# A change to a kernel

A Trainium2 kernel in Tile. Each change is traced through the code before it is run; then its result is given, and at the end why.

## The inputs

From the reference program:

~~~python
D_MODEL = 1024
BATCH = 1
SEQ = 2048
DEPTH = 1
N_HEADS = 16
HEAD_DIM = D_MODEL // N_HEADS
N_MIXERS = 2
CHUNK = 64
LEFT_CHUNKS = 8
BAND = (LEFT_CHUNKS + 1) * CHUNK
REL_CLIP = 128
N_REL = (CHUNK - 1) + REL_CLIP + 1
Q_BLOCK = 128
D_FF = int(math.ceil(D_MODEL * 8 / 3 / 256) * 256)
N_A_LAYERS = (DEPTH + N_MIXERS - 1) // N_MIXERS
RMS_EPS = 1e-6
kernel_name = "hybrid_chunkattn_stickbreak_trunk"
_drawn_inputs = setup_inputs
def setup_inputs(seed: int = 0) -> dict:
    key = jax.random.key(seed)
    ks = jax.random.split(key, 12)
    d, f = D_MODEL, D_FF
    nrm = lambda k, shape, fan: jax.random.normal(k, shape, jnp.float32) * (fan ** -0.5)
    gain = lambda k: 1.0 + 0.02 * jax.random.normal(k, (DEPTH, d), jnp.float32)
    return {
        "x": jax.random.normal(ks[0], (BATCH, SEQ, d), jnp.float32),
        "g_pre_mix": gain(ks[1]),
        "g_post_mix": gain(ks[2]),
        "w_qkv": nrm(ks[3], (DEPTH, d, 3 * d), d),
        "w_o": nrm(ks[4], (DEPTH, d, d), d),
        "rel_bias": 0.5 * jax.random.normal(ks[5], (N_A_LAYERS, N_HEADS, N_REL), jnp.float32),
        "g_pre_ffn": gain(ks[6]),
        "g_post_ffn": gain(ks[7]),
        "w_gate": nrm(ks[8], (DEPTH, d, f), d),
        "w_up": nrm(ks[9], (DEPTH, d, f), d),
        "w_down": nrm(ks[10], (DEPTH, f, d), f),
    }
def setup_inputs(seed=0):
    import zlib
    import numpy as np
    out = dict(_drawn_inputs(seed))
    spreads = {}
    factors = {'g_post_mix': 3.414, 'g_pre_ffn': 3.305, 'g_post_ffn': 4.957}
    for name, (base, spread) in spreads.items():
        noise = np.random.default_rng([zlib.crc32(name.encode()), seed]).standard_normal(out[name].shape)
        drawn = base * np.exp(spread * noise) if base else spread * noise
        out[name] = __import__('jax').numpy.asarray(drawn.astype(out[name].dtype))
    for name, factor in factors.items():
        out[name] = (out[name] * factor).astype(out[name].dtype)
    return out
~~~

## The kernel

This version passes the check below. Parts that the changes do not touch are left out, as marked.

~~~python
from collections import deque
from contextlib import ExitStack
import concourse.bass as bass
import concourse.tile as tile
from concourse import mybir
from concourse._compat import with_exitstack
from concourse.masks import make_identity
F32 = mybir.dt.float32
F32R = mybir.dt.float32r
I32 = mybir.dt.int32
AF = mybir.ActivationFunctionType
ALU = mybir.AluOpType
PSUM = bass.MemoryType.PSUM
DRAM = bass.MemoryType.DRAM
P = 128
D = 1024
SEQ = 2048
# ... lines 18 to 20 left out
KT = D // P
HALF = 512
GROUP = 2 * HALF
NG = SEQ // GROUP
NQ = SEQ // HALF
# ... lines 26 to 32 left out
BLOCKS = ("B11", "B21", "T1", "T2", "B22", "T3", "T4")
FACTOR = {"B11": "A11", "B21": "A12", "T1": "S1", "T2": "S2", "B22": "S4", "T3": "S3", "T4": "A22"}
BLOCK_AT = {"A11": 0, "A21": 1, "A22": 2, "A12": 3}
C512 = 0.216
# ... lines 37 to 50 left out
):
    nc = tc.nc
    pe, act, dve, pool = nc.tensor, nc.scalar, nc.vector, nc.gpsimd
    last_sp, last_pool = [None], [None]
    class sp:
        @staticmethod
        def dma_start(dst, src):
            last_sp[0] = nc.sync.dma_start(dst, src)
    const = ctx.enter_context(tc.tile_pool(name="const", bufs=1))
    dram = ctx.enter_context(tc.tile_pool(name="dram", bufs=1, space=DRAM))
    wp = ctx.enter_context(tc.tile_pool(name="wp", bufs=2))
    hp = ctx.enter_context(tc.tile_pool(name="hp", bufs=2))
    xp = ctx.enter_context(tc.tile_pool(name="xp", bufs=2))
    ps = ctx.enter_context(tc.tile_pool(name="ps", bufs=2, space=PSUM))
    ident = const.tile([P, P], F32, name="ident")
    make_identity(nc, ident)
    neg_half = const.tile([P, 1], F32, name="neg_half")
    dve.memset(neg_half, -0.5)
    ones = const.tile([P, 1], F32, name="ones")
    dve.memset(ones, 1.0)
    gt = const.tile([P, 4, KT], F32, name="gt")
    sp.dma_start(gt, gains)
    PRE_MIX, POST_MIX, PRE_FFN, POST_FFN = range(4)
    x1_d = [dram.tile([P, KT, HALF], F32, name=f"x1_{i}") for i in range(2 * NG)]
    q_d = [[dram.tile([P, 2, HALF], F32, name=f"q_{p}_{n}") for p in range(NPAIR)] for n in range(NQ)]
    k_d = [[dram.tile([P, 2, HALF], F32, name=f"k_{p}_{n}") for p in range(NPAIR)] for n in range(NQ)]
    v_d = [dram.tile([P, 4, D], F32, name=f"v_{n}") for n in range(NQ)]
# ... lines 78 to 83 stand in the diff
    def bias_rows():
        ext = phase["fp"].tile([P, 1024], F32, tag="w4", name="ext", bufs=phase["w4"])[0:NH, 0:EXT]
        dve.memset(ext, 0.0)
        sp.dma_start(ext[:, 64 : 64 + N_REL], rel_bias)
        dve.tensor_copy(
            ext[:, 64 + N_REL :],
# ... lines 90 to 96 stand in the diff
            self = super().__new__(cls, (t[:, 0, :], t[:, 1, :]))
            self.both = t
            return self
    def w_tile(name):
        t = wp.tile([P, 2, 1024], F32R, tag="w", name=f"w_{name}", bufs=4)
        return Parts(t)
    def split_part(hi, lo, raw):
        act.activation(hi, raw, AF.Copy)
        dve.tensor_tensor(lo, raw, hi.bitcast(F32), op=ALU.subtract)
    raws = []
    def fetch():
        n = len(raws)
        if n == len(plan):
# ... lines 110 to 121 stand in the diff
        n = len(ready) - (c > 0)
        if n == len(raws):
            return
        if c == 0:
            ready.append([w_tile(f"{n}_{i}") for i in range(2)])
        split_part(*ready[n][c], raws[n][c])
    taken = [0]
    class Slab:
        def __init__(self, tiles):
            self.tiles = tiles
        def part(self, which, k, c):
            n = (k % 4) * 256
            return self.tiles[k // 4][which][:, n + c.start : n + c.stop]
        def hi(self, k, c=slice(0, 256)):
            return self.part(0, k, c)
        def lo(self, k, c=slice(0, 256)):
            return self.part(1, k, c)
    def take():
        n = taken[0]
        taken[0] += 1
        if len(raws) == n:
            fetch()
        if len(ready) == n:
            part_split(0)
            part_split(1)
        fetch()
        return Slab(ready[n])
    def dense_bank(n):
        if "psf" in phase and n % 2:
            return bank("mm")
        return ps.tile([P, HALF], F32, tag="mm", name="mm")
    def products(pt, a_hi, a_lo, b_hi, b_lo, first, last, go_on=False):
        pe.matmul(pt, a_hi, b_hi, start=first, stop=False, skip_group_check=go_on)
        pe.matmul(pt, a_hi, b_lo, start=False, stop=False, skip_group_check=go_on)
        pe.matmul(pt, a_lo, b_hi, start=False, stop=last, skip_group_check=go_on)
    later = deque()
    credit = [0.0]
    def tick(w):
        credit[0] += w
        while later and credit[0] >= later[0][0]:
            cost, step = later.popleft()
            credit[0] -= cost
            step()
        if not later:
            credit[0] = 0.0
# ... lines 167 to 169 left out
    def behind(w, n, lag, load, use):
        def one(k):
            def go():
                if k < n:
                    load(k)
                if k >= lag:
                    use(k - lag)
            return w * n / (n + lag), go
        return [one(k) for k in range(n + lag)]
    def pause(w):
        return [(w, lambda: None)]
    turn = [0]
    def scratch(name):
        n = turn[0] % (4 + phase.get("tmp", 0))
        turn[0] += 1
        if n >= 4:
            return phase["fp"].tile([P, HALF], F32, tag="tmp", name=name, bufs=phase["tmp"])
# ... lines 187 to 189 left out
    def io(name):
        return xp.tile([P, HALF], F32, tag="io", name=name, bufs=3)
    def row_tile(tag, name):
        return phase["fp" if "fp" in phase else "ap"].tile([P, HALF], F32, tag=tag, name=name, bufs=1)
    def nrm_tile(name):
        return row_tile("nrm", name)
    def add_square(src, total, first, eng=dve, sq=None):
# ... lines 197 to 203 left out
    def rstd_steps(total, dst, wait=8.0, keep=None, bank=None, extra=None, then=None):
        nb = total.shape[-1] // P
        bank = bank or norm_bank
        r = {}
        def by_token():
            pt = bank("pssq")
            for b in range(nb):
                terms = [total] if extra is None else [total, extra]
# ... lines 212 to 220 left out
        def back():
# ... lines 222 to 225 left out
        return [(1.0, by_token)] + pause(wait) + [(1.0, back)]
# ... lines 227 to 249 left out
        steps = [parts] + [lambda: None] * 3 + [added, lambda: None, guess]
# ... lines 251 to 257 left out
        return ps.tile([P, 4, P], F32, tag="mm", name=name)
    def spread(r, dst, bank=norm_bank):
        act.activation(dst, transposed(r, dst.shape[-1] // P, bank), AF.Copy)
    def transposed(r, nb, bank):
        pt = bank("prs")
# ... lines 263 to 265 left out
    def split(hi, lo, src, eng=dve):
        act.activation(hi, src, AF.Copy)
        eng.tensor_tensor(lo, src, hi.bitcast(F32), op=ALU.subtract)
    def hb_tile(n, dtype=F32R, shape=(2, 4, HALF)):
        n_ht[0] += 1
        pool_ = hp if n < 4 else phase["fp"]
        return pool_.tile([P, *shape], dtype, tag=f"hb{n}", name=f"hb{n}_{n_ht[0]}", bufs=1)
    class Cols:
        def __init__(self, slots):
            self.tiles = [hb_tile(n) for n in slots]
        def hi(self, k, c=slice(0, HALF)):
            return self.tiles[k // 4][:, 0, k % 4, c]
        def lo(self, k, c=slice(0, HALF)):
            return self.tiles[k // 4][:, 1, k % 4, c]
    class Post:
        def __init__(self, y, total, gain, res, dst):
            self.y, self.total, self.gain, self.res, self.dst = y, total, gain, res, dst
# ... lines 283 to 295 left out
    SEQ_OF = (1, 0, 2, 3)
    phase = {}
    ats, values, osums = {}, {}, {}
# ... lines 299 to 323 left out
    def emit_qk(n, p, which, src, t=None):
        scale = (0.125, 1.0)[which]
        if t is None:
            t = narrow("t")
        dve.tensor_tensor(t, src, rows_of[n], op=ALU.mult)
        hi, lo = ((emit_room.pop(0) if emit_room else narrow(m)).bitcast(F32R) for m in ("hi", "lo"))
        act.activation(hi, t, AF.Copy, scale=scale)
        dve.scalar_tensor_tensor(lo, t, scale, hi.bitcast(F32), op0=ALU.mult, op1=ALU.subtract)
        for a, part in enumerate((hi, lo)):
# ... lines 333 to 343 left out
    def later_banks():
        stack_s.close()
        phase["pss"] = stack_s.enter_context(tc.tile_pool(name="pss1", bufs=2, space=PSUM, reuse_waits="tile"))
        st_of[:] = [phase["pss"].tile([P, 3 * HALF], F32, name="st", bufs=1)] * 2
        ring.append(phase["pss"].tile([P, HALF], F32, name="tt2", bufs=1))
    class Attend:
        def __init__(self, n, p):
            self.n, self.p = n, p
            self.prev = n > 0
            self.alone = n == SEQ_OF[0]
            self.sc = {}
            self.rest = []
            self.pT = None
        def bank(self, name):
            if self.alone and name != "t5":
                return ps.tile([P, HALF], F32, tag="mm", name="tt")
            if self.alone:
                return ring[0]
            turn_of[0] += 1
            return ring[turn_of[0] % 3]
        def load(self, begin=False):
# ... lines 365 to 393 left out
        def blocks(self, ib):
# ... lines 395 to 397 left out
        def scores(self, ib):
            ap = phase["ap"]
            q, kk = self.q, self.kk
            cols = slice(ib * P, ib * P + P)
# ... lines 402 to 415 left out
            rows = ap.tile([P, 8], F32, tag="rows", name="rows", bufs=4)
# ... lines 417 to 433 left out
        def scaled(self):
            ib, rows, n = self.open
# ... lines 436 to 443 left out
        def transposed(self, ib):
# ... lines 445 to 447 left out
            cols = slice(ib * P, ib * P + P)
            sc = [self.sc.pop((ib, h)) for h in range(2)]
            blocks = self.blocks(ib)
            for h in range(2):
                part = blocks[:4]
# ... lines 453 to 455 left out
                dst = self.pT[:, h, 0 : len(part), cols]
# ... lines 457 to 462 left out
            if self.prev:
                self.rest.append((sc, blocks[4], ib))
        def fifth(self):
            if len(self.rest) < 2:
                return
            tt = self.bank("t5").rearrange("p (h t b) -> p h t b", h=2, t=2)
            for t, (sc, (r, b), ib) in enumerate(self.rest):
                for h in range(2):
                    pe.transpose(tt[:, h, t, :], sc[h][:, b * P : b * P + P], ident)
            cols = slice(self.rest[0][2] * P, self.rest[1][2] * P + P)
            self.rest = []
            with tc.high_priority(offset=400):
                act.activation(self.pT[:, :, 4, cols].rearrange("p h (t b) -> p h t b", t=2), tt, AF.Copy)
        def output(self):
            n, p = self.n, self.p
            v = values[n, p // 2]
            terms = [(0, 4, 0, HALF)]
            for r in range(1, 5 if self.prev else 4):
                if self.prev:
                    terms.append((r, r - 1, 0, r * P))
                if r < 4:
                    terms.append((r, 4 + r, r * P, HALF))
            po = ring[1] if self.alone else self.bank("po")
            for m, (r, kb, c0, c1) in enumerate(terms):
                for h in range(2):
                    c = (p % 2) * P + h * 64
                    pe.matmul(
# ... lines 490 to 511 stand in the diff
                for k in range(KT):
                    products(pt, w.hi(k, c), w.lo(k, c), src.hi(k), src.lo(k), k == 0, k == KT - 1)
                    yield 3 * C512
                    if k == 3 and len(ready) == taken[0] and dt % 2:
                        part_split(0)
                    elif k == KT - 2 and dt % 2 and len(ready) > taken[0]:
                        part_split(1)
                t = io("y")
# ... lines 520 to 525 stand in the diff
            self.slot = dict(zip(("B21", "B22", "T3", "T4", "B11", "T1", "T2"), slots))
            self.r = [const.tile([P, 4], F32, tag="hr", name="hr", bufs=8) for _ in range(2)]
            self.t, self.raw, self.done = {}, {}, set()
        def sums(self, w, on_all=False, which=range(2)):
            steps = []
            if on_all:
                self.rows = []
            for t in which:
                c = {}
                def load(k, t=t, c=c):
                    c[k] = io("sum") if on_all else narrow("sum")
                    sp.dma_start(c[k], self.src[t][:, k, :])
                def use(k, c=c):
                    if k == 0 and on_all:
                        self.total = phase["fp"].tile([P, HALF], F32, tag="tot", name="row", bufs=2)
                        self.rows.append(self.total)
                    elif k == 0:
                        self.total = nrm_tile("total")
                    here = c.pop(k)
                    add_square(here, self.total, k == 0, sq=None if on_all else here)
                steps += behind(w, KT, 2 if on_all else 1, load, use)
                if on_all:
                    steps.append((0.0, lambda t=t: later.extendleft(reversed(root_steps(self.rows[t], 1.5)))))
                    continue
                steps.append((8.0, lambda t=t: rstd_steps(self.total, None, keep=self.r[t])[0][1]()))
            return steps
        def spreads(self):
            self.rows = []
            def one(t):
                row = phase["fp"].tile([P, HALF], F32, tag="tot", name="row", bufs=2)
                self.rows.append(row)
                spread(self.r[t], row)
            return [(1.0, lambda t=t: one(t)) for t in range(2)]
# ... lines 559 to 564 left out
        def put(self, name, k, src, scale=None):
            if name not in self.t:
                self.t[name] = hb_tile(self.slot[name])
            hi, lo = (self.t[name][:, n, k, :] for n in range(2))
            if scale is None:
                split(hi, lo, src)
                return
            act.activation(hi, src, AF.Copy, scale=scale)
            dve.scalar_tensor_tensor(lo, src, scale, hi.bitcast(F32), op0=ALU.mult, op1=ALU.subtract)
        def build(self, part, w, prep, lazy=False):
# ... lines 575 to 582 left out
            def at(name, half, k):
# ... lines 584 to 608 left out
            def t1(k):
                a, b = at("T3", 1, k), at("T3", 0, k)
                prep(1, k, b)
                dve.tensor_tensor(a, a, b, op=ALU.subtract)
                self.put("T1", k, a, gain(k))
# ... lines 614 to 638 left out
            one = {"B11": b11, "B21": b21, "T1": t1, "T2": t2, "B22": b22, "T3": t3_, "T4": t4_}[part]
            def step(k):
                one(k)
                if k == 3:
                    self.done.add(part)
# ... lines 644 to 651 left out
        def all(self, w):
            steps, c = [], {}
            def load(k):
                c[k] = [io("b11"), io("b12"), io("b22"), narrow("b21")]
                each(self.column, k)
            def each(go, k):
                for dst, t, kk in zip(c[k], (0, 1, 1, 0), (k, k, k + 4, k + 4)):
                    go(dst, t, kk)
            def one(k):
                each(self.norm, k)
                b11, b12, b22, b21 = c[k]
                for name, src in (("B11", b11), ("B22", b22), ("B21", b21)):
                    self.put(name, k, src)
            def two(k):
                b11, b12, b22, b21 = c[k]
                t3 = narrow("t3")
                dve.tensor_tensor(t3, b12, b22, op=ALU.subtract)
                dve.tensor_tensor(b12, b11, b12, op=ALU.subtract)
                self.put("T3", k, t3)
                self.put("T1", k, b12)
            def three(k):
                b11, b12, b22, b21 = c.pop(k)
                dve.tensor_tensor(b22, b22, b12, op=ALU.add)
                dve.tensor_tensor(b21, b21, b22, op=ALU.subtract)
                self.put("T2", k, b22)
                self.put("T4", k, b21)
            for k in range(4):
                steps += [(w, lambda k=k, f=f: f(k)) for f in (load, one, two, three)]
            return steps
    NC = NF // 2
    def down_at(c):
# ... lines 683 to 705 stand in the diff
        def ahead(self, u):
            items, loaded, made = self.items, self.loaded, self.made
            while len(loaded) < len(items) and len(loaded) <= u + items[len(loaded)][2]:
                loaded.append(items[len(loaded)][0]())
            while len(made) < len(loaded) and len(made) <= u + items[len(made)][3]:
                made.append(items[len(made)][1](loaded[len(made)]))
        def take(self):
            self.ahead(self.used)
            self.used += 1
            return self.made[self.used - 1]
    sums_d = {}
    def stored_items(src, key, ahead=None):
        def load(n):
            a = FACTOR[n]
            t = phase["fp"].tile([P, 1024], F32, tag="w4", name="raw4", bufs=phase["w4"])
            sp.dma_start(t, src[BLOCK_AT[a]] if a in BLOCK_AT else sums_d[key][a])
            return t
        def make(n, t):
            w = w_tile(f"w{key}_{n}")
            split_part(*w, t)
            return w
        ahead = ahead or {}
        return [(lambda n=n: load(n), lambda t, n=n: make(n, t), *ahead.get(n, (6, 3))) for n in BLOCKS]
    def block_items(src, key, early=True, ahead=None):
        r = {}
        sums_d[key] = {a: dram.tile([P, 1024], F32, name=f"s_{key}_{a}") for a in ("S1", "S2", "S3", "S4")}
        def fetch_(names):
            for a in names:
                r[a] = phase["fp"].tile([P, 1024], F32, tag="w4", name="raw4", bufs=phase["w4"])
                sp.dma_start(r[a], src[BLOCK_AT[a]])
        def sum_(name, to, a, b, op=ALU.add):
            dve.tensor_tensor(r[to], r[a], r[b], op=op)
            last_pool[0] = pool.dma_start(sums_d[key][name], r[to])
        def make(n):
# ... lines 740 to 742 left out
            done = BLOCKS.index(n) - (not early)
# ... lines 744 to 751 left out
        at = {"B11": ("A11", "A12"), "B21": ("A21", "A22")}
        if not early:
            at = {"B11": ("A11",), "B21": ("A12",), "T1": ("A21", "A22")}
        ahead = ahead or {}
# ... lines 756 to 758 left out
    def v_items(g):
        ahead = [{n: (8, 2 + h) for n in BLOCKS} for h in range(2)]
# ... lines 761 to 765 left out
    def down_stream(g, n, c):
        a = FACTOR[n]
        def load():
            raw, cols = narrow("raw_d"), narrow("raw_a")
            sp.dma_start(raw, w_d[BLOCK_AT[a], c] if a in BLOCK_AT else sum_d[a][c])
            sp.dma_start(cols, a_d[g][n][:, c, :])
            return raw, cols
        def make(got):
            raw, cols = got
            hi, lo = (t[:, :HALF] for t in w_tile(f"d{g}_{n}_{c}"))
            split_part(hi, lo, raw)
            t = phase["fp"].tile([P, 2, HALF], F32R, tag="w4", name="a", bufs=phase["w4"])
            split(t[:, 0, :], t[:, 1, :], cols)
            return hi, lo, t
        return load, make, 4, 3
    def bank(name):
        return phase["psf"].tile([P, HALF], F32, tag="pd", name=name, bufs=6)
    def gate_up(g, b):
        big = xp.tile([P, 10, HALF], F32, tag="big", name="terms", bufs=1)
        def product(pts, name, first, after):
            if b.raw:
                b.need(name)
            hi, lo = back.take()
# ... lines 789 to 799 left out
        for c in range(NC):
            p1, p5, u2 = ([big[:, 3 * n + c % 2, :], big[:, 3 * n + 2, :]] for n in range(3))
            t = {}
            if (g, c) == (0, 0):
                p1 = [narrow("p1") for _ in range(2)]
            def copy(pts, dst):
                return lambda i: act.activation(dst[i], pts[i], AF.Copy)
            def put(n):
                sp.dma_start(a_d[g][n][:, c, :], t[n])
# ... lines 809 to 859 left out
    def down(g, store, between=lambda n: None):
        end = g == NG - 1
        p = xp.tile([P, 10, HALF], F32, tag="big", name="terms", bufs=1)
        p1, p5 = ([p[:, 4 * n + d, :] for d in range(4)] for n in range(2))
# ... lines 864 to 866 left out
                bank("pd") if d < 2 or not late else ps.tile([P, HALF], F32, tag="mm", name="pd")
                for d in range(4)
            ]
        def product(pts, first, after, parts=(whole,), tail=2):
# ... lines 871 to 894 left out
        def copy(pts, to):
            return lambda d, _: act.activation(to[d], pts[d], AF.Copy)
        def add(a, b_, op=ALU.add):
            return lambda dst: dve.tensor_tensor(dst, a, b_, op=op)
# ... lines 899 to 937 left out
    class Late:
        def __init__(self, y, gain, res, dst, n=None):
            self.y, self.gain, self.res, self.dst, self.n = y, gain, res, dst, n
        def sums(self, w):
            c = {}
            def load(dt):
                c[dt] = io("y")
                sp.dma_start(c[dt], self.y[:, dt, :])
            def use(dt):
                if dt == 0:
                    self.total = nrm_tile("total")
                add_square(c.pop(dt), self.total, dt == 0)
            return behind(w, KT, 2, load, use)
        def rstd(self, wait):
            return [(0.0, lambda: later.extendleft(reversed(root_steps(self.total, wait))))]
        def rows(self, wait):
            def go():
                self.total = osums[self.n]
                later.extendleft(reversed(rstd_steps(self.total, self.total, wait)))
            return [(0.0, go)]
        def write(self, w, eng=dve, lag=2):
            c = {}
            def load(dt):
                c[dt] = y, res = narrow("y"), io("res")
                sp.dma_start(y, self.y[:, dt, :])
                sp.dma_start(res, self.res[:, dt, :])
# ... lines 964 to 974 left out
        for at, some in steps:
# ... lines 976 to 980 left out
        for at, f in placed:
# ... lines 982 to 986 left out
        p1, z = ([big[:, 4 * n + m, :] for m in range(4)] for n in range(2))
        def put(n, m, u, a, b_, op=ALU.add, eng=act):
            t = narrow("v")
            dve.tensor_tensor(t, a, b_, op=op)
            emit_v(n, m, u, t, eng)
# ... lines 992 to 1021 left out
    def queries_keys(g, b, big, after, during=lambda name, m: None):
# ... lines 1023 to 1040 left out
            def copy(pts, dst):
                return lambda i: act.activation(dst[i], pts[i], AF.Copy)
# ... lines 1043 to 1054 left out
                    pb.extend(ps.tile([P, HALF], F32, tag="mm", name="pb") for _ in range(2))
# ... lines 1056 to 1072 left out
    def project():
        warm = ps.tile([P, HALF], F32, tag="mm", name="warm")
        for _ in range(20):
# ... lines 1076 to 1080 left out
        def build(g, part, w=0.0):
# ... lines 1082 to 1085 left out
        def roots_by_tokens(n, w, back, small=False):
# ... lines 1087 to 1089 left out
            def load(b):
                if b == 0:
                    c["sum"] = const.tile([P, 8], F32, tag="ssq", name="ssq", bufs=2)
                c[b] = io("xt") if small else phase["fp"].tile([P, D], F32, tag="w4", name="xt", bufs=phase["w4"])
                sp.dma_start(c[b], xt[4 * n + b // cuts][:, b % cuts * width : b % cuts * width + width])
# ... lines 1095 to 1107 left out
                    rows_of[n] = phase["fp"].tile([P, HALF], F32, tag="tot", name="row", bufs=2)
# ... lines 1109 to 1123 left out
        for k, (_, f) in enumerate(build(0, "B11")):
# ... lines 1125 to 1134 left out
        for g in range(NG):
# ... lines 1136 to 1141 left out
            def after(name, g=g):
                if g + 1 == NG:
                    if name == "T1":
                        jobs[0].load(True)
                    elif name == "B22":
                        open_attention()
                    elif name == "T3":
                        flat = hb_tile(0, F32).rearrange("d s a c -> d (s a c)")
                        emit_room.extend(flat[:, HALF * m : HALF * m + HALF] for m in range(4))
                    return
                if name == "B11":
                    now(build(1, "L11") + build(1, "L12"))
                elif name == "B21":
                    now(build(1, "L21") + build(1, "L22"))
                elif name == "T1":
                    later.extend(timed((0.5, build(1, "B11", 1.8))))
                elif name == "T4":
                    later.extend(timed(
                        (0.5, build(1, "B21", 2.2)), (11.0, build(1, "T1", 2.5)), (24.0, build(1, "T2", 4.0)),
                        (42.0, build(1, "B22", 2.5)), (53.0, build(1, "T4", 2.5)), (64.0, build(1, "T3", 2.0)),
                    ))
            def during(name, m, g=g):
                t = {("T3", 3): 0, ("T3", 7): 1, ("T4", 3): 2}.get((name, m))
                if g + 1 == NG and t is not None:
                    jobs[0].scores(t)
                    if t < AHEAD - 1:
                        jobs[0].scaled()
            yield from queries_keys(g, groups[g], big, after, during)
    def ffn():
        for g in range(NG):
            i = 2 * g
# ... lines 1173 to 1180 stand in the diff
            yield from gate_up(g, blocks[g])
            drain()
            if g == 0:
                halves = [Late(y_d[t], POST_FFN, x1_d[i + t], out[i + t]) for t in range(2)]
                later.extend(blocks[1].all(12.0))
                def spill(t, dt, here, put):
                    dst = narrow("y")
                    put(dst)
                    sp.dma_start(y_d[t][:, dt, :], dst)
                yield from down(g, spill)
                drain()
                continue
            N = HALF // 2
            y = [hb_tile(4 + t, F32, (KT, HALF)) for t in range(2)]
            res = [hb_tile((6, 0)[t], F32, (KT, HALF)) for t in range(2)]
            total, begun, last_sq, rows_ = [], set(), {}, [None, None]
            for t in range(2):
                sp.dma_start(res[t], x1_d[i + t])
                total.append(phase["fp"].tile([P, HALF], F32, tag="tot", name="total", bufs=2))
            def keep(t, dt, here, put):
                put(y[t][:, dt, here])
                if t == 0 and dt == KT - 1:
                    last_sq[here.start] = narrow("sq")[:, : here.stop - here.start]
                    act.activation(last_sq[here.start], y[t][:, dt, here], AF.Square)
                else:
                    add_square(y[t][:, dt, here], total[t][:, here], t not in begun)
# ... lines 1207 to 1210 left out
            def finish(r, here, n):
                w = here.stop - here.start
                r = r.rearrange("p (o t) -> p o t", o=1).to_broadcast([P, 2, w])
                def one(k, eng):
                    a, b_ = (v[:, k : k + 2, here] for v in (y[0], res[0]))
                    dve.tensor_tensor(a, a, r, op=ALU.mult)
                    eng.tensor_tensor(b_, b_, a, op=ALU.add)
                    sp.dma_start(out[i][:, k : k + 2, here], b_)
                return [lambda k=k: one(k, pool if k < KT - 2 * n else dve) for k in range(0, KT, 2)]
            def roots(here, then):
                return rstd_steps(
                    total[0][:, here], None, 3.0, extra=last_sq[here.start], then=then,
                    bank=lambda name: bank(name).rearrange("p (a b) -> p a b", a=4),
                )
            def ended(n):
                if n == 0:
                    post = Post([y[1][:, dt, :] for dt in range(KT)], total[1], POST_FFN, res[1], out[i + 1])
                    later.extend(pause(6.0) + rstd_steps(post.total, post.total, 5.0) + post.finish(2.0, 2))
                    return
                drain()
                first, second = slice(0, N), slice(N, HALF)
                def hold(m):
                    return lambda r: rows_.__setitem__(m, r)
                if n == 1:
                    later.extend(pause(1.0) + roots(first, hold(0)))
                    return
                def end():
                    for step in finish(rows_[0], first, 3):
                        step()
                    for step in finish(rows_[1], second, 2):
                        step()
                later.extend(roots(second, hold(1)) + [(0.0, end)])
            yield from down(g, keep, ended)
            drain()
    def open_ffn(n):
        phase["w4"], phase["tmp"] = ((8, 3), (6, 5))[n]
# ... lines 1247 to 1253 stand in the diff
    for g in range(NG):
        items.extend(v_items(g))
# ... lines 1256 to 1262 stand in the diff
    back = Stream(items)
    stack_a, stack_s, stack_f = ExitStack(), ExitStack(), [ExitStack(), ExitStack()]
    ctx.enter_context(tc.manual_schedule(engines={mybir.EngineType.PE}))
    jobs = [Attend(n, p) for n in SEQ_OF for p in range(NPAIR)]
    AHEAD = 3
    def open_attention():
        drain()
        stack_f[0].close()
        phase.clear()
        phase["ap"] = stack_a.enter_context(tc.tile_pool(name="ap", bufs=2, reuse_waits="tile"))
        phase["psa"] = stack_a.enter_context(tc.tile_pool(name="psa", bufs=2, space=PSUM, reuse_waits="tile"))
        phase["pss"] = stack_s.enter_context(tc.tile_pool(name="pss0", bufs=2, space=PSUM, reuse_waits="tile"))
        first_banks()
        with tc.high_priority(offset=300):
            jobs[1].load()
    open_ffn(0)
    sums_, done = weight_sums(), 0.0
    for c in project():
        tick(c / (3 * C512))
        done += c / (3 * C512)
        if 350.0 < done and done % 8.0 < 1.0:
            next(sums_, None)
    drain()
    lates = [Late(o_d[n], POST_MIX, x[n], x1_d[n], n) for n in range(NQ)]
    work, owed, left = iter(()), [0.0], [0.0]
    def fill(t):
        owed[0] += t
        while owed[0] > 0:
            c = next(work, None)
            if c is None:
                owed[0] = 0.0
                return
            left[0] -= c
            owed[0] -= c
            tick(c / (3 * C512))
    slots = 4 * len(jobs)
    per = slots // NQ
    def ahead(t):
        if t == per:
            later_banks()
        if t < slots:
# ... lines 1304 to 1309 stand in the diff
            fill(0.5 * share)
            low = jobs[t // 4 - 1].output()
            if t % per == 0:
                low()
                low = lambda: None
                n = t // per - 1
# ... lines 1316 to 1321 stand in the diff
                    later.extend(blocks[0].sums(2.0, which=[SEQ_OF[n - 1]]))
        if t == 16:
            fetch()
# ... lines 1325 to 1330 stand in the diff
            jobs[(t + AHEAD - 1) // 4].scaled()
        ahead(t + AHEAD)
        if t > 0 and t % 4 == 0:
            low()
        fill(share if t % 4 < 3 else 0.5 * share)
# ... lines 1336 to 1355 stand in the diff
    ))
    done = 0.0
    for c in ffn():
        tick(c / (3 * C512))
        done += c / (3 * C512)
        if 40.0 < done and done % 8.0 < 1.0:
            next(sums_, None)
    drain()
    stack_f[1].close()
_INS = ["x", "xt", "gains", "w_qk", "w_v", "w_o", "rel_bias", "w_gu", "w_d"]
def _layout(inputs):
    import numpy as np
    a = {k: np.asarray(v) for k, v in inputs.items()}
    def rows(w):
        return np.transpose(w.reshape(-1, P, w.shape[1]), (1, 0, 2))
    wqkv, wo, wg, wu, wd = (rows(a[n][0]) for n in ("w_qkv", "w_o", "w_gate", "w_up", "w_down"))
    def blocks(a, b):
# ... lines 1373 to 1401 left out
def kernel(**inputs):
# ... lines 1403 to 1406 left out
    arrays, args = {}, []
    laid = _layout(inputs)
    for name in _INS:
        v = np.ascontiguousarray(laid[name])
        arrays[f"in_{name}"] = v
        args.append(nc.dram_tensor(f"in_{name}", v.shape, mybir.dt.from_np(v.dtype), kind="ExternalInput").ap())
# ... lines 1413 to 1418 left out
~~~

## The check

Each version is built for the chip and then run in the instruction-level simulator with its race detector on. The run must end, and the outputs must be finite and agree with the reference within bounds. A version can fail by a data race, a semaphore race, a deadlock, NaN or inf, wrong values, a read of memory that it has not written, or a refusal by the build. The simulator fills memory that was never written with NaN and refuses most reads of bytes that still belong to an earlier tile. Tile gives a tile its slot at its first write; tiles of one tag take their slots in the order in which the code first writes them, while other ready work may be reordered; a deadlock over slots is found when the kernel is built.

## Change 1, to the kernel above

~~~diff
--- before.py
+++ after.py
@@ -78,6 +78,9 @@
     o_d = [dram.tile([P, KT, HALF], F32, name=f"o_{n}") for n in range(NQ)]
     y_d = [dram.tile([P, KT, HALF], F32, name=f"y_{i}") for i in range(2)]
     a_d = [{n: dram.tile([P, NF // 2, HALF], F32, name=f"a{n}_{g}") for n in BLOCKS} for g in range(NG)]
+    at_d = dram.tile([P, KT, HALF], F32, name="at")
+    p1_d = dram.tile([P, 4, HALF], F32, name="p1")
+    sum_o = {n: [dram.tile([P, 1024], F32, name=f"o_{n}_{c}") for c in range(2)] for n in ("S1", "S2", "S3", "S4")}
     sum_d = {n: dram.tile([NF // 2, P, HALF], F32, name=f"d_{n}") for n in ("S1", "S2", "S3", "S4")}
     n_ht = [0]
     ext_d = dram.tile([NH, EXT], F32, name="ext_d")
@@ -90,7 +93,9 @@
             ext[:, 63 + N_REL : 64 + N_REL].to_broadcast([NH, EXT - 64 - N_REL]),
         )
         sp.dma_start(ext_d, ext)
-    plan = [w_o[c] for c in range(4)] * NQ
+    halves_of = [w_o[c][:, n : n + 1024] for c in range(4) for n in (0, 1024)]
+    o_at = {n: [halves_of[i], halves_of[i + 2]] for n, i in (("A11", 0), ("A12", 1), ("A21", 4), ("A22", 5))}
+    plan = [halves_of[2 * c : 2 * c + 2] for c in range(4)] * (NQ - 2) + [o_at["A11"], o_at["A12"], sum_o["S1"]]
     ready = []
     class Parts(tuple):
         def __new__(cls, t):
@@ -110,12 +115,11 @@
             return
         parts = []
         for c in range(2):
-            here = slice(c * 1024, c * 1024 + 1024)
             if "fp" in phase:
                 part = phase["fp"].tile([P, 1024], F32, tag="w4", name=f"raw_{n}_{c}", bufs=phase["w4"])
             else:
                 part = phase["ap"].tile([P, 1024], F32, tag="raw", name=f"raw_{n}_{c}", bufs=2)
-            sp.dma_start(part, plan[n][:, here])
+            sp.dma_start(part, plan[n][c])
             parts.append(part)
         raws.append(parts)
     def part_split(c):
@@ -490,22 +494,29 @@
                         po[heads[h], c0:c1], v[:, kb, c : c + 64], self.pT[:, h, r, c0:c1],
                         start=m == 0, stop=m == len(terms) - 1,
                     )
+            if n == SEQ_OF[-1]:
+                if p == 0:
+                    ats[n] = hb_tile(2, F32, (KT, HALF))
+                with tc.high_priority(offset=400):
+                    act.activation(ats[n][:, p, :], po, AF.Copy)
+                return lambda: None
             if p == 0:
                 ats[n] = Cols(((0, 1), (2, 3))[SEQ_OF.index(n) % 2])
             with tc.high_priority(offset=400):
                 act.activation(ats[n].hi(p), po, AF.Copy)
+            if n == SEQ_OF[-2]:
+                t = io("at")
+                act.activation(t, po, AF.Copy)
+                sp.dma_start(at_d[:, p, :], t)
             def low():
                 with tc.high_priority(offset=400):
                     dve.tensor_tensor(ats[n].lo(p), po, ats[n].hi(p).bitcast(F32), op=ALU.subtract)
             return low
     def o_quarter(n):
         src = ats[n]
-        last = n == SEQ_OF[-1]
         osums[n] = row_tile("osum", f"osum_{n}") if SEQ_OF.index(n) % 2 else const.tile([P, HALF], F32, name=f"osum_{n}", tag="osum", bufs=1)
         for d2 in range(KT // 2):
             w = take()
-            if last and d2 == KT // 2 - 1:
-                back.ahead(-2)
             for dt in (2 * d2, 2 * d2 + 1):
                 pt = dense_bank(dt)
                 c = slice((dt % 2) * P, (dt % 2) * P + P)
@@ -520,6 +531,134 @@
                 act.activation(t, pt, AF.Copy)
                 sp.dma_start(o_d[n][:, dt, :], t)
                 add_square(pt, osums[n], dt == 0)
+    def o_first(src):
+        for half in range(2):
+            w = take()
+            for d in range(4):
+                pt = dense_bank(d)
+                if half:
+                    p1 = io("p1")
+                    sp.dma_start(p1, p1_d[:, d, :])
+                for k in range(4):
+                    hi, lo = w.tiles[d // 2]
+                    c = slice(k * 256 + d % 2 * P, k * 256 + d % 2 * P + P)
+                    products(pt, hi[:, c], lo[:, c], src.hi(4 * half + k), src.lo(4 * half + k), k == 0, k == 3)
+                    yield 3 * C512
+                    if (d, k) == (2, 3):
+                        part_split(0)
+                    elif (d, k) == (3, 2):
+                        part_split(1)
+                if half:
+                    dve.tensor_tensor(p1, p1, pt, op=ALU.add)
+                    sp.dma_start(o_d[SEQ_OF[-2]][:, d, :], p1)
+                else:
+                    t = io("y")
+                    act.activation(t, pt, AF.Copy)
+                    sp.dma_start(p1_d[:, d, :], t)
+    class Columns:
+        def __init__(self):
+            self.at2 = hb_tile(3, F32, (KT, HALF))
+            self.at3 = None
+            self.t = {}
+        def load(self, half):
+            here = slice(4 * half, 4 * half + 4)
+            sp.dma_start(self.at2[:, here, :], at_d[:, here, :])
+        def t1(self, k):
+            dve.tensor_tensor(self.at2[:, k, :], ats[SEQ_OF[-1]][:, k, :], self.at2[:, k, :], op=ALU.subtract)
+        def others(self, k, which=range(3)):
+            at2, at3 = self.at2, ats[SEQ_OF[-1]]
+            if 0 in which:
+                dve.tensor_tensor(at2[:, k, :], at3[:, 4 + k, :], at2[:, k, :], op=ALU.subtract)
+            if 1 in which:
+                dve.tensor_tensor(at2[:, 4 + k, :], at2[:, 4 + k, :], at2[:, k, :], op=ALU.subtract)
+            if 2 in which:
+                dve.tensor_tensor(at3[:, k, :], at3[:, k, :], at3[:, 4 + k, :], op=ALU.subtract)
+        def put(self, name, k):
+            slot, src, at, sign = {
+                "T1": (0, self.at2, k, 1), "T2": (1, self.at2, k, 1), "T4": (6, self.at2, 4 + k, 1),
+                "T3": (4, ats[SEQ_OF[-1]], k, 1), "B22": (5, ats[SEQ_OF[-1]], 4 + k, -1),
+            }[name]
+            if name not in self.t:
+                self.t[name] = hb_tile(slot)
+            hi, lo = (self.t[name][:, n, k, :] for n in range(2))
+            if sign > 0:
+                split(hi, lo, src[:, at, :])
+                return
+            act.activation(hi, src[:, at, :], AF.Copy, scale=-1.0)
+            dve.scalar_tensor_tensor(lo, src[:, at, :], -1.0, hi.bitcast(F32), op0=ALU.mult, op1=ALU.subtract)
+    def o_items():
+        def load(src):
+            t = phase["fp"].tile([P, 1024], F32, tag="w4", name="raw4", bufs=phase["w4"])
+            sp.dma_start(t, src)
+            return t
+        def make(name, t):
+            w = w_tile(f"o_{name}")
+            split_part(*w, t)
+            return w
+        return [
+            (lambda src=src: load(src), lambda t, n=n, c=c: make(f"{n}_{c}", t), 6, 3)
+            for n, both in (("S2", sum_o["S2"]), ("S3", sum_o["S3"]), ("S4", sum_o["S4"]), ("A22", o_at["A22"]))
+            for c, src in enumerate(both)
+        ]
+    def o_rest(cols):
+        first, second = SEQ_OF[-2:]
+        banks_y = [bank("pd") for _ in range(2)] + [ps.tile([P, HALF], F32, tag="mm", name="pd") for _ in range(2)]
+        banks_x = [bank("pd") for _ in range(4)]
+        terms = {}
+        def product(pts, name, begin, slab, after):
+            b = cols.t[name]
+            for d in range(4):
+                if d % 2 == 0:
+                    hi, lo = slab[d // 2] if slab else back.take()
+                elif slab and d == 3:
+                    back.ahead(-2)
+                for k in range(4):
+                    c = slice(k * 256 + d % 2 * P, k * 256 + d % 2 * P + P)
+                    products(
+                        pts[d], hi[:, c], lo[:, c], b[:, 0, k, :], b[:, 1, k, :],
+                        begin and k == 0, k == 3, not begin,
+                    )
+                    yield 3 * C512
+                after(d)
+        def one(d):
+            return terms["one"][:, d, :]
+        def two(d):
+            return terms["one"][:, 4 + d, :]
+        def three(d):
+            return terms["two"][:, d, :]
+        def store(n, dt, t):
+            sp.dma_start(o_d[n][:, dt, :], t)
+        def begin():
+            terms["one"] = hb_tile(3, F32, (KT, HALF))
+            sp.dma_start(terms["one"][:, 0:4, :], p1_d)
+        def second_terms():
+            terms["two"] = hb_tile(2, F32, (KT, HALF))
+        def after_t2(d):
+            dve.tensor_tensor(two(d), one(d), banks_x[d], op=ALU.subtract)
+        def after_t3(d):
+            dve.tensor_tensor(three(d), banks_x[d], one(d), op=ALU.subtract)
+            dve.tensor_tensor(three(d), three(d), banks_y[d], op=ALU.add)
+            store(second, 4 + d, three(d))
+        def after_b22(d):
+            dve.tensor_tensor(two(d), two(d), banks_y[d], op=ALU.subtract)
+            store(second, d, two(d))
+        def after_t4(d):
+            dve.tensor_tensor(one(d), banks_x[d], one(d), op=ALU.subtract)
+            store(first, 4 + d, one(d))
+        def put(name):
+            return [(1.0, lambda k=k: cols.put(name, k)) for k in range(4)]
+        later.extend(
+            put("T2") + put("T4") + [(0.0, begin)] + put("T3") + put("B22") + [(0.0, second_terms)]
+        )
+        slab = take().tiles
+        back.ahead(-4)
+        yield from product(banks_y, "T1", True, slab, lambda d: None)
+        while "two" not in terms:
+            later.popleft()[1]()
+        yield from product(banks_x, "T2", True, None, after_t2)
+        yield from product(banks_x, "T3", False, None, after_t3)
+        yield from product(banks_y, "B22", False, None, after_b22)
+        yield from product(banks_x, "T4", False, None, after_t4)
     class Blocks:
         def __init__(self, src, gain, slots):
             self.src, self.gain = src, gain
@@ -683,23 +822,25 @@
         return {n: w_d[BLOCK_AT[n], c] for n in BLOCK_AT}, {n: sum_d[n][c] for n in sum_d}
     units = [down_at(c) for c in range(NC)]
     def weight_sums():
-        def long(t):
-            return t.rearrange("(a b) c -> a (b c)", b=2)
-        def copy(to, a):
+        def long(t, wide):
+            return t.rearrange("(a b) c -> a (b c)", b=2) if wide else t
+        def copy(to, a, wide):
             with tc.issue_after(last_sp[0].ins):
-                last_sp[0] = nc.sync.dma_start(long(to), long(a), max_dma_last_dim=8192)
-        def add(to, a):
+                last_sp[0] = nc.sync.dma_start(long(to, wide), long(a, wide), max_dma_last_dim=8192)
+        def add(to, a, wide):
             with tc.issue_after(last_pool[0].ins):
-                pool.dma_start(long(to), long(a), accum_op=ALU.add, max_dma_last_dim=8192)
-        steps = [[] for _ in range(4 * len(units) + 16)]
-        for u, (src, dst) in enumerate(units):
+                pool.dma_start(long(to, wide), long(a, wide), accum_op=ALU.add, max_dma_last_dim=8192)
+        both = [({n: o_at[n][c] for n in o_at}, {n: sum_o[n][c] for n in sum_o}) for c in range(2)]
+        steps = [[] for _ in range(4 * len(units) + 24)]
+        for u, (src, dst) in enumerate(both + units):
             at = 8 * (u // 2) + u % 2
+            wide = u >= 2
             for n, (to, a) in enumerate((("S1", "A21"), ("S3", "A11"), ("S2", "A11"), ("S4", "A12"))):
-                steps[at + 2 * n].append((copy, dst[to], src[a]))
+                steps[at + 2 * n].append((copy, dst[to], src[a], wide))
             for n, to, a in ((2, "S1", src["A22"]), (4, "S2", dst["S1"]), (5, "S3", src["A21"]), (7, "S4", dst["S2"])):
-                steps[at + 2 * n].append((add, dst[to], a))
+                steps[at + 2 * n].append((add, dst[to], a, wide))
         for step in steps:
-            yield [f(to, a) for f, to, a in step]
+            yield [f(*args) for f, *args in step]
     class Stream:
         def __init__(self, items):
             self.items, self.loaded, self.made, self.used = items, [], [], 0
@@ -1173,8 +1314,8 @@
             if g == 0:
                 later.extend(pause(12.0))
                 for n in (NQ - 2, NQ - 1):
-                    later.extend(lates[n].rows(5.0) + lates[n].write(12.0))
-                later.extend(pause(24.0) + blocks[1].sums(10.0, True))
+                    later.extend(lates[n].sums(5.0) + lates[n].rstd(1.5) + lates[n].write(10.0))
+                later.extend(pause(16.0) + blocks[1].sums(10.0, True))
             else:
                 for late in halves:
                     later.extend(late.sums(10.0) + late.rstd(1.5) + late.write(14.0))
@@ -1247,7 +1388,7 @@
         phase["fp"] = stack_f[n].enter_context(tc.tile_pool(name=f"fp{n}", bufs=2, reuse_waits="tile"))
         phase["psf"] = stack_f[n].enter_context(tc.tile_pool(name=f"psf{n}", bufs=2, space=PSUM, reuse_waits="tile"))
     blocks = [
-        Blocks([x1_d[2 * g + t] for t in range(2)], PRE_FFN, ((0, 3, 5, 4, 6, 1, 2), (0, 1, 2, 3, 4, 5, 6))[g])
+        Blocks([x1_d[2 * g + t] for t in range(2)], PRE_FFN, ((5, 3, 0, 1, 4, 2, 6), (5, 2, 6, 3, 1, 0, 4))[g])
         for g in range(NG)
     ]
     front, items = None, []
@@ -1256,7 +1397,7 @@
         for c in range(NPAIR // 2):
             ahead = {"B11": (6, 2), "T1": (6, 2)} if c == 0 else None
             items.extend(stored_items(w_qk[c], f"q{c}", ahead) if g else block_items(w_qk[c], f"q{c}", True, ahead))
-    front, items = Stream(items), []
+    front, items = Stream(items), o_items()
     for g in range(NG):
         items.extend(i for c in range(NC) for i in (stored_items if g else block_items)(w_gu[c], f"g{c}"))
         items.extend(down_stream(g, n, c) for n in down_order(g) for c in range(NC))
@@ -1304,6 +1445,7 @@
             jobs[t // 4].scores(t % 4)
             if t % 4 == 3 and t // 4 + 2 < len(jobs):
                 jobs[t // 4 + 2].load()
+    cols = None
     for t in range(slots):
         share = left[0] / max(per - t % per - 1, 1)
         if t > 0 and t % 4 == 0:
@@ -1316,6 +1458,10 @@
                 fill(1e9)
                 drain()
                 work, left[0] = o_quarter(SEQ_OF[n]), KT * KT * 3 * C512
+                if n == NQ - 2:
+                    work, left[0] = o_first(ats[SEQ_OF[n]]), left[0] / 2
+                    cols = Columns()
+                    cols.load(0)
                 if n > 0:
                     late = lates[SEQ_OF[n - 1]]
                     later.extend(pause(5.0) + late.rows(4.0) + late.write(3.0, pool, 1))
@@ -1325,6 +1471,19 @@
         elif t in (20, 22):
             part_split(t // 2 - 10)
         job = jobs[t // 4]
+        if cols is not None:
+            s = t % per
+            if s == 6:
+                cols.load(1)
+            if s in (5, 9, 13, 17):
+                cols.t1(s // 4 - 1)
+            elif s in (18, 19, 22, 23):
+                cols.put("T1", (18, 19, 22, 23).index(s))
+            elif s in (21, 25, 29):
+                cols.others(s // 4 - 5, (0,))
+            elif s in (26, 27, 30):
+                cols.others((26, 27, 30).index(s), (1, 2))
+            tick(1.0)
         job.transposed(t % 4)
         job.fifth()
         if t + AHEAD - 1 < slots:
@@ -1336,20 +1495,23 @@
     jobs[-1].output()()
     fill(1e9)
     drain()
+    cols.others(3)
     stack_s.close()
     stack_a.close()
     phase.clear()
     open_ffn(1)
     first = lambda part, w: blocks[0].build(part, w, lambda t, k, x_: blocks[0].norm(x_, t, k))
-    for part in ("L11", "L21", "L12", "L22"):
-        first(part, 0.0)[0][1]()
-        if part == "L11":
-            fetch()
-    later.extend(blocks[0].spreads() + timed(
-        (3.0, first("B11", 2.5)), (15.0, first("B21", 2.5)), (28.0, first("T1", 4.0))
-    ))
-    for c in o_quarter(NQ - 1):
+    for w, step in blocks[0].spreads():
+        step()
+    work, done = o_rest(cols), 0.0
+    for c in work:
+        if done == 0.0:
+            later.extend(timed(
+                (2.0, first("L11", 0.0)), (2.0, first("L12", 0.0)), (18.0, first("L21", 0.0)), (18.0, first("L22", 0.0)),
+                (33.0, first("B11", 2.5)), (49.0, first("B21", 2.5)), (58.0, first("T1", 2.0)),
+            ))
         tick(c / (3 * C512))
+        done += 1.0
     drain()
     later.extend(timed(
         (0.5, first("T2", 3.0)), (13.0, first("B22", 2.0)), (22.0, first("T4", 2.0)), (31.0, first("T3", 1.0)),
~~~

### Trace

1. The hunks, in order.
 - New DRAM tiles `at_d`, `p1_d`, `sum_o`. `plan` shrinks to 8 + 3 entries; `fetch` loads `plan[n][c]`.
 - `output`: chunk 3 goes whole into `hb2`; chunk 2 also goes to `at_d` through `io`.
 - `o_first`, `Columns`, `o_items`, `o_rest` are new: tags `hb0`–`hb6`, `w`, `w4`, `io`, banks `pd` and `mm`.
 - `weight_sums` gains two units and a `wide` flag.
 - `ffn` takes `sums`/`rstd` in place of `rows`.
 - `Blocks` slots are permuted; `back` begins with `o_items()`.
 - The attention loop drives `Columns`; the tail runs `o_rest`, with `L11`…`T1` timed.

2. Weight blocks. `halves_of` has index 2c + half. A11 = [0],[2] (outputs 0–511, k 0–3), A12 = [1],[3], A21 = [4],[6], A22 = [5],[7]. The column index `k * 256 + d % 2 * P` in tile `d // 2` matches the old `Slab.part` reading for k < 4.

3. Do the signs combine? Sums are plain adds: S1=A21+A22, S2=A11+S1, S3=A11+A21, S4=A12+S2. Columns: T1=B12−B11, T2=B22−T1, T4=B21−T2, T3=B12−B22, B22 negated.
 - `three` = S2T2+S3T3−A11B11+S1T1. B22 gets S2−S3=A22; B12 gets −S2+S3+S1=A21; B11 gets S2−A11−S1=0. Right for C22.
 - `two` = P1−S2T2−S1T1+S4B22 gives A11B12+A12B22.
 - `one` = S2T2+S3T3+A22T4−P1: B11 gets S2−A22−A11=A21, B21 gets A22, the others 0.
 The stores `store(second, 4 + d…)`, `store(second, d…)` and `store(first, 4 + d…)` agree, and `o_first` writes rows 0–3 of the first chunk.

4. Who writes `sum_o` before its reads? Units 0 and 1 have copies at steps 0–7 and adds at 4,5 (S1), 8,9 (S2), 10,11 (S3), 14,15 (S4). `project` is about 672 triples; from 350 on, one step per 8 gives about 40 steps. All 16 are traced before attention. The last unit, u=12, ends at 48+14=62, below 4·11+24=68. The remaining steps finish near triple 270 of the FFN, ahead of `down`. The accumulating DMAs depend on DRAM tiles that Tile tracks.

5. Slabs. Two `o_quarter` calls take 0–7, `o_first` takes 8 and 9, `o_rest` takes 10. `take` for slab 9 fetches raw 10; `part_split` at (2,3) and (3,2) of half 1 makes ready[10]. Two slabs of two tiles fill the four `w` slots, and the slot pair being refilled belongs to a slab already finished. Then `fetch` returns at `n == len(plan)`.

6. Attention loop: slots=128, per=32. At t=96, `fill(1e9)` and `drain()` finish the chunk-0 quarter, which read hb2 and hb3. `Columns` then takes hb3, and `load(0)` reads `at_d` rows 0–3, whose last row (p=7) was emitted by `output` at the same t. hb2 is taken at t=100.
 - `t1` at s=5,9,13,17 has k=0..3; `at3[k]` is written at s=4,8,12,16.
 - `others(k,(0,))` at 21,25,29 needs `at3[4+k]` from 20,24,28 and T1 put at 18,19,22. Kinds (1,2) at 26,27,30 follow. k=3 is `cols.others(3)` after the last output.

7. Does T1 seize hb0 while `o_first` still needs it? `self.t["T1"]` in slot 0 is first written at s=18; chunk 2's tile 0 is read by half 0, triples 1–16. `left` = 32 triples, `share` = left/(31−s). After s=17, left is about 32·13/30 ≈ 13.9, so about 18 triples are traced. Half 0 is past, by a margin of two triples; half 1 reads hb1 only. T2 takes hb1 after the work is drained.

8. `io` has 3 slots; `p1` is held for four triples while `late.write` allocates `res`. A `res` load may wait for the `p1` add. That add needs matmuls and an earlier load, none of which depends on the `res` that waits; the following `sums` token matmul comes many ticks later. No cycle appears.

9. `o_rest`. `later` holds 16 puts of cost 1. T1 yields 16 times with tick 1.0, so puts, `begin` and `second_terms` are all done by then. `begin` retakes hb3 after T2 and T4 have read `at2`; `second_terms` retakes hb2 after T3 and B22 have read `at3`. The `while` loop pops nothing further.

10. Blocks' slots against these, with 16 ticks of offset: L11/L12 at 18 (T1 product ended at 16; T3 slot 0), L21/L22 at 34 (T2 ended at 32; slot 1), B11 at 49 in hb4 (T3 ended at 48), B21 at 65 in hb5 (B22 ended at 64), T1 at 74 in hb2 (`three` last stored about 48, `two` is in hb3). T2 in hb6 and B22 in hb3 come after `drain`. The mapping of L parts to tiles is in left-out lines; `at("T3", 1, k), at("T3", 0, k)` in `t1` fits.

11. PSUM: `banks_y` two `pd` + two `mm`, `banks_x` four `pd`: 6 + 2, every slot held. Is another bank asked for meanwhile? `spreads` now runs beforehand, and the timed builds print no bank request. Reading `banks_x` between groups and then adding with start=False is sound: the Trainium skill says a matmul without first_mm accumulates where the written bit is set, and hardware allows a synchronised mid-group read; here each product also ends with stop at `k == 3`, and the later products set `skip_group_check`. Each DVE instruction has one PSUM input, the limit the same page gives.

12. `back`: `ahead(-4)` loads 3; `ahead(-2)` loads 5 and makes 2, into slab 9's slots. The first take makes items 2,3 in slab 10's slots, after T1. At u=3, `w4` holds items 6,7 plus A11,A12,A21,A22 if the block items use (6,3): exactly 6 of 6. Their real values are left out.

13. `ffn`: `Late.sums` reads `o_d` rows all stored by now; the `nrm` tag already serves `halves` in the same pool. `write` fills x1_d[2], x1_d[3] before `blocks[1].sums`.

14. Weighing: no certain fault was found. The riskiest access is T1's first write to hb0 at s=18, closed by `work, left[0] = o_first(ats[SEQ_OF[n]]), left[0] / 2` and its pace; the tight `w4` count comes next. The expected result is a pass, with a slot deadlock the main alternative.

Verdict before the run: it passes the check (chance of passing: 75 in 100).

### Result

The version passed the check.

## Why change 1 passed

A near version deadlocked:

~~~text
DeadlockException: Deadlock detected!
Tile hb1_38_9870 (needed by I-9871, InstDMACopy from kernel.py::58) is waiting for a slot of tag 'hb1' of pool 'hp' (bufs=1); all of that tag's slots are held by hb1_31_9679.
Tile prs_9787 (needed by I-9788, InstMatmult from kernel.py::268) is waiting for a slot of tag 'mm' of pool 'ps' (bufs=2); all of that tag's slots are held by pd_9662, pd_9663.
Tile w_o_S4_0_9828 (needed by I-9829, InstActivation from kernel.py::109) is waiting for a slot of tag 'w' of pool 'wp' (bufs=4); all of that tag's slots are held by w_o_S2_0_9745, w_o_S2_1_9748, w_o_S3_0_9777, w_o_S3_1_9780.
[cut]
~~~

From that version to this one:

~~~diff
--- before.py
+++ after.py
@@ -603,5 +603,5 @@
     def o_rest(cols):
         first, second = SEQ_OF[-2:]
-        banks_y = [ps.tile([P, HALF], F32, tag="mm", name="pd") for _ in range(2)] + [bank("pd") for _ in range(2)]
+        banks_y = [bank("pd") for _ in range(2)] + [ps.tile([P, HALF], F32, tag="mm", name="pd") for _ in range(2)]
         banks_x = [bank("pd") for _ in range(4)]
         terms = {}
@@ -1502,10 +1502,12 @@
     open_ffn(1)
     first = lambda part, w: blocks[0].build(part, w, lambda t, k, x_: blocks[0].norm(x_, t, k))
+    for w, step in blocks[0].spreads():
+        step()
     work, done = o_rest(cols), 0.0
     for c in work:
         if done == 0.0:
-            later.extend(blocks[0].spreads() + timed(
-                (0.0, first("L11", 0.0)), (0.0, first("L12", 0.0)), (16.0, first("L21", 0.0)), (16.0, first("L22", 0.0)),
-                (31.0, first("B11", 2.5)), (47.0, first("B21", 2.5)), (57.0, first("T1", 2.0)),
+            later.extend(timed(
+                (2.0, first("L11", 0.0)), (2.0, first("L12", 0.0)), (18.0, first("L21", 0.0)), (18.0, first("L22", 0.0)),
+                (33.0, first("B11", 2.5)), (49.0, first("B21", 2.5)), (58.0, first("T1", 2.0)),
             ))
         tick(c / (3 * C512))
~~~

`o_rest` fills every bank it can ask for: `banks_y` takes two `pd` and both `mm` slots, `banks_x` the other four of six `pd`. Its two `mm` banks stay live from product T1 until `after_b22` has read them. A further `mm` request on the PE between those points cannot be met.

`spread` makes one: it calls `transposed`, which asks `bank("prs")`. The message places `prs` in tag `mm`, like the printed `return ps.tile([P, 4, P], F32, tag="mm", name=name)`.

The passing version runs `for w, step in blocks[0].spreads():` and `step()` before `work, done = o_rest(cols), 0.0`. Each `prs` is copied out and freed before the `mm` banks of `banks_y` are first written.

The near version queued `blocks[0].spreads()` in `later`, behind 16 puts of cost 1, so they came up after T1's 16 triples. There `prs_9787` waits for `mm`, held by `pd_9662` and `pd_9663`. With the PE under `tc.manual_schedule`, the products that would free them likely stand behind that matmul. The other two waits likely follow: `hb1_38_9870`, a DMA needing T2's hb1, and `w_o_S4_0_9828`, needing slots of S2 and S3 not yet used up.

The rule comes from the message: all slots of the tag are held.

On a chip. No chip run of this version is shown, and a pass in the simulator leaves that open.

The trace in hindsight. No step that the verdict rests on is shown false. Step 6 slips in an aside: rows 0–3 of `at_d` end at p=3, emitted at t=80; p=7, emitted at t=96, is the last row of the whole tile, so `load(0)` has more room than the step says. Step 11 decided it: it counted "6 + 2, every slot held", asked whether another bank is requested meanwhile, and closed it with `spreads` running beforehand. Recounted: 2 + 4 of `pd`, 2 of 2 `mm`. Step 14 nevertheless ranked T1's write to hb0 and the `w4` count as riskiest; the near run shows the `mm` request was a real edge.

Left-out lines or guesses carried step 4 ("about 672 triples"), step 10 (the L parts' tiles, `timed`), step 11 (no bank request inside `build`) and step 12 (the block items' (6,3)). The pass settles for this build that the `w4`, `io` and hb slots free in time.

To carry over. With the PE under `tc.manual_schedule`, when a new matmul phase holds every bank of a tag across several products, list each step queued in `later` that will run inside it and check whether any asks for that tag on the PE; such a step can come before the phase or after its banks are read, or take a bank of another tag that has a free slot.
